# A change to a kernel

A Trainium2 kernel in Tile. Each change is traced through the code before it is run; then its result is given, and at the end why.

## The inputs

From the reference program:

~~~python
D_MODEL = 1024
BATCH = 1
SEQ = 256
DEPTH = 1
N_HEADS_A = 8
HEAD_DIM = 64
WIDTH_A = N_HEADS_A * HEAD_DIM
IDX_HEADS = 8
IDX_DIM = 64
TOPK_MAX = 256
N_HEADS_B = 8
WIDTH_B = N_HEADS_B * HEAD_DIM
N_BUCKETS = 32
MAX_DISTANCE = 128
PEER_HEADS = 8
N_KEYS = 128
N_EXPERTS = N_KEYS * N_KEYS
PEER_QDIM = 256
PEER_HALF = PEER_QDIM // 2
PEER_TOPK = 16
Q_BLOCK = 128
TOK_CHUNK = 128
EPS = 1e-6
IN_SPLIT_SIZES = (WIDTH_A, WIDTH_A, WIDTH_A,
                  IDX_HEADS * IDX_DIM, IDX_DIM, IDX_HEADS,
                  WIDTH_B, WIDTH_B, WIDTH_B,
                  D_MODEL, D_MODEL)
IN_WIDTH = 3 * WIDTH_A + IDX_HEADS * IDX_DIM + IDX_DIM + IDX_HEADS + 3 * WIDTH_B + 2 * D_MODEL
MEM_LEN = 256
CONV_CH = D_MODEL // 4
MOBA_WIDTH = D_MODEL // 2
N_MOBA_HEADS = MOBA_WIDTH // HEAD_DIM
GLA_WIDTH = D_MODEL // 4
N_GLA_HEADS = 4
GLA_DV = GLA_WIDTH // N_GLA_HEADS
GLA_DK = GLA_DV // 2
GLA_KEY_WIDTH = N_GLA_HEADS * GLA_DK
GLA_GATE_RANK = 16
GLA_CHUNK = 64
def setup_inputs(seed=0):
    out = dict(first_inputs(seed))
    for name, value in second_inputs(seed + 1).items():
        if name != "x":
            out[name + "_2"] = value
    return out
def setup_inputs(seed=0):
    import zlib
    import numpy as np
    out = dict(_drawn_inputs(seed))
    spreads = {}
    factors = {'b_ada': 3.869,
     'norm1_g': 3.13,
     'norm2_g': 2.907,
     'sc_conv_b_2': 6.102,
     'gla_b_gate_2': 8.0,
     'gla_norm_g_2': 4.015,
     'norm_xattn_g_2': 8.0,
     'norm_mem_g_2': 7.302,
     'ffn_conv_b_2': 23.552,
     'norm_ffn_g_2': 8.0}
    for name, (base, spread) in spreads.items():
        noise = np.random.default_rng([zlib.crc32(name.encode()), seed]).standard_normal(out[name].shape)
        drawn = base * np.exp(spread * noise) if base else spread * noise
        out[name] = __import__('jax').numpy.asarray(drawn.astype(out[name].dtype))
    for name, factor in factors.items():
        out[name] = (out[name] * factor).astype(out[name].dtype)
    return out
~~~

## The kernel

This version passes the check below. Parts that the changes do not touch are left out, as marked.

~~~python
import math
from contextlib import ExitStack
import numpy as np
import concourse.bass as bass
import concourse.tile as tile
from concourse import mybir
FT = mybir.dt.float32
FR = mybir.dt.float32r
BF = mybir.dt.bfloat16
U32 = mybir.dt.uint32
AF = mybir.ActivationFunctionType
OP = mybir.AluOpType
AX = mybir.AxisListType
PSUM = bass.MemoryType.PSUM
DRAM = bass.MemoryType.DRAM
T = 256
D = 1024
KT = 8
EPS = 1e-6
NEG = -3.0e38
TAKEN = -3.4e38
ORDER = "awawawawwawawawa"
STICKS = "01ggg0gg1g20gg1g3g2g3gg2gg3"
SPLIT = 4
FIRST = 2
N_PRE = (33, 37, 40)
ROUTE_PER = (1, 1, 2)
class Scratch:
    def __init__(self, flat):
        self.flat, self.at, self.names = flat, 0, {}
    def tile(self, shape, dtype, name=None, tag=None, bufs=1):
        key = (name, tuple(shape))
        views = self.names.setdefault(key, [])
        if len(views) < bufs:
            n = int(np.prod(shape[1:]))
            v = self.flat[:shape[0], self.at:self.at + n]
            self.at += n
            assert self.at <= self.flat.shape[1]
            if len(shape) == 3:
                v = v.rearrange("p (a b) -> p a b", b=shape[2])
            elif len(shape) == 4:
                v = v.rearrange("p (a b c) -> p a b c", b=shape[2], c=shape[3])
            views.append(v if dtype == FT else v.bitcast(dtype))
        else:
            views.append(views.pop(0))
        return views[-1]
class Turns:
    def __init__(self, scratch, turns):
        self.scratch, self.turns = scratch, turns
    def tile(self, shape, dtype, name=None, tag=None, bufs=None):
        return self.scratch.tile(shape, dtype, name="w_" + name, bufs=bufs or self.turns)
class Net:
    def __init__(self, ctx, tc, ap, dbg=None):
        self.ctx = ctx
        self.tc, self.nc, self.ap, self.dbg = tc, tc.nc, ap, dbg or (lambda *a: None)
        self.const = ctx.enter_context(tc.tile_pool(name="const", bufs=1))
        self.raw = ctx.enter_context(tc.tile_pool(name="raw", bufs=4))
        self.split_p = ctx.enter_context(tc.tile_pool(name="split", bufs=3))
        self.psp = ctx.enter_context(tc.tile_pool(name="ps", bufs=2, space=PSUM))
        self.hnp = ctx.enter_context(tc.tile_pool(name="hnp", bufs=1, side="right"))
        self.dram = ctx.enter_context(tc.tile_pool(name="dram", bufs=1, space=DRAM))
    def ps(self, shape, tag="mm"):
        return self.psp.tile(shape, FT, name="ps_" + tag, tag=tag, bufs={"acc": 4, "mm": 2, "sm": 2}[tag])
    def weights(self, src, eng="v", hl=None, behind=None):
        nc = self.nc
        raw = self.raw.tile([128, 1024], FT, name="wraw")
        nc.sync.dma_start(raw, src)
        h, l = hl or [self.split_p.tile([128, 1024], FR, name=n) for n in ("wh", "wl")]
        nc.scalar.activation(h, raw, AF.Copy)
        with self.tc.issue_after(behind.ins) if behind else ExitStack():
            (nc.vector if eng == "v" else nc.gpsimd).tensor_tensor(l, raw, h.bitcast(FT), op=OP.subtract)
        return h, l
    def hi_lo(self, name):
        return [self.hnp.tile([128, KT, T], FR, name=f"{name}{i}", tag=f"hn{i}") for i in range(2)]
    def split(self, h, l, src, chunk=512):
        nc = self.nc
        n = 1
        for s in src.shape[1:]:
            n *= s
        if len(src.shape) == 3:
            step = max(1, chunk // src.shape[2])
            for i in range(0, src.shape[1], step):
# ... lines 83 to 88 left out
    def split_scaled(self, h, l, src, g):
        nc = self.nc
        nc.scalar.activation(h, src, AF.Copy, scale=g)
        self.last_low = nc.vector.scalar_tensor_tensor(l, src, g, h.bitcast(FT), op0=OP.mult, op1=OP.subtract)
    def mm3(self, out, a, b, first, last, **kw):
        mm = self.nc.tensor.matmul
        mm(out, a[0], b[0], start=first, stop=False, **kw)
        mm(out, a[0], b[1], start=False, stop=False, **kw)
        self.last_mm = mm(out, a[1], b[0], start=False, stop=last, **kw)
    def fm_block(self, w, x, kts=KT, off=0, out=None):
        ps = self.ps([128, T]) if out is None else out
        for k in range(kts):
            o = off + k * 128
            self.mm3(ps, (w[0][:, o:o + 128], w[1][:, o:o + 128]), (x[0][:, k, :], x[1][:, k, :]),
                     k == 0, k == kts - 1)
        return ps
    def tm_block(self, src, x, ncol, engs, consume):
        per = 1024 // ncol
        ps = [self.ps([128, ncol], "acc") for _ in range(2)]
        for c in range(KT // per):
            w = self.weights(src[c], engs[c % 2])
            for i in range(per):
                k = c * per + i
                for tb in range(2):
                    t = slice(tb * 128, tb * 128 + 128)
                    self.mm3(ps[tb], (x[0][:, k, t], x[1][:, k, t]),
                             (w[0][:, i * ncol:(i + 1) * ncol], w[1][:, i * ncol:(i + 1) * ncol]),
                             k == 0, k == KT - 1)
        for tb in range(2):
            consume(tb, ps[tb])
    def exp_ln_table(self, after):
        with self.tc.issue_after(after.ins):
            i = self.nc.scalar.add_instruction(mybir.InstLoadActFuncSet(
                act_func_set_id=6, name=self.nc.get_next_instruction_name(), engine=mybir.EngineType.Activation))
        return i.ins
    def rsqrt(self, pool, out, ms, shape):
        nc = self.nc
        r = pool.tile(shape, FT, name="rs_r")
        with self.tc.issue_after(self.table):
            nc.scalar.activation(r, ms, AF.Ln)
            self.last_exp = nc.scalar.activation(r, r, AF.Exp, scale=-0.5)
        t = pool.tile(shape, FT, name="rs_t")
        nc.vector.tensor_mul(t, r, r)
        nc.vector.tensor_mul(t, t, ms)
        nc.vector.tensor_scalar(t, t, -0.5, 1.5, op0=OP.mult, op1=OP.add)
        nc.vector.tensor_mul(out, r, t)
    def squares(self, pool, tot, x, j, eng=None):
        nc = self.nc
        sq = pool.tile([128, T], FT, name="sq", bufs=4 if eng else 2) if j else tot
        nc.scalar.activation(sq, x[:, j], AF.Square)
        if j:
            (eng or nc.vector).tensor_tensor(tot, tot, sq, op=OP.add)
    def square_sum(self, tot):
        ps = self.ps([128, 2], "sm")
        for tb in range(2):
            self.last_sum = self.nc.tensor.matmul(ps[:, tb:tb + 1], tot[:, tb * 128:tb * 128 + 128],
                                                  self.ones[:, :1], start=True, stop=True)
        return ps
    def rstd(self, pool, ps):
        ms = pool.tile([128, 2], FT, name="ms")
        self.nc.vector.tensor_scalar(ms, ps, 1.0 / D, EPS, op0=OP.mult, op1=OP.add)
        r = pool.tile([128, 2], FT, name="rcol")
        self.rsqrt(pool, r, ms, [128, 2])
        return r
    def spread(self, pool, rc, name):
        nc = self.nc
        r = pool.tile([128, T], FT, name=name)
        dg = pool.tile([128, 2, 128], FT, name="diag")
        ps = self.ps([128, 2, 128], "sm")
        for tb in range(2):
            nc.vector.tensor_scalar(dg[:, tb], self.ident, rc[:, tb:tb + 1], None, op0=OP.mult)
            self.last_sum = nc.tensor.matmul(ps[:, tb], self.ones, dg[:, tb], start=True, stop=True)
        nc.scalar.activation(r, ps.rearrange("p a b -> p (a b)"), AF.Copy)
        return r
    def all_squares(self, pool, x, name):
        tot = pool.tile([128, T], FT, name=name)
        for j in range(KT):
            self.squares(pool, tot, x, j)
        return tot
    def constants(self):
        nc, c = self.nc, self.const
        self.relx = c.tile([128, 256], FT, name="relx")
        nc.gpsimd.iota(self.relx, pattern=[[1, 256]], base=-128, channel_multiplier=-1,
                       allow_small_or_imprecise_dtypes=True)
        diag = self.relx[:, 128:256]
        self.ident = c.tile([128, 128], FT, name="ident")
        nc.vector.tensor_scalar(self.ident, diag, 0.0, None, op0=OP.is_equal)
        self.ones = c.tile([128, 128], FT, name="ones")
        nc.vector.memset(self.ones, 1.0)
        self.io128 = c.tile([128, 128], FT, name="io128")
        nc.gpsimd.iota(self.io128, pattern=[[1, 128]], base=0, channel_multiplier=0,
                       allow_small_or_imprecise_dtypes=True)
        self.vecs = c.tile([128, 7, 8], FT, name="vecs")
        self.b_ada = c.tile([128, 48], FT, name="b_ada")
        self.mod = c.tile([128, 48], FT, name="mod")
        self.gs = c.tile([128, 2, 8], FT, name="gs")
    def load_cond(self, pool):
        nc = self.nc
        row = pool.tile([1, D], FT, name="crow")
        nc.sync.dma_start(row, self.ap["c"])
        self.cond = pool.tile([128, D], FT, name="cond")
        for z in range(2):
            cs = slice(512 * z, 512 * z + 512)
            ps = self.ps([128, 512], "mm")
            nc.tensor.matmul(ps, self.ones[0:1, :], row[:, cs], start=True, stop=True)
            self.last_act = nc.scalar.activation(self.cond[:, cs], ps, AF.Silu)
        self.condd = self.dram.tile([1, D], FT, name="condd")
        nc.scalar.dma_start(self.condd, self.cond[0:1, :])
    def ada_one(self, pool, j, w=None):
        nc = self.nc
        if w is None:
            w = self.raw.tile([128, D], FT, name="wraw")
        nc.sync.dma_start(w, self.ap["w_ada"][j])
        junk = pool.tile([128, D], FT, name="junk")
        self.last_ada = nc.vector.scalar_tensor_tensor(junk, w, 1.0, self.cond, op0=OP.mult, op1=OP.mult,
                                                       accum_out=self.mod[:, j:j + 1])
    def ada_end(self, j0, j1):
        self.nc.vector.tensor_add(self.mod[:, j0:j1], self.mod[:, j0:j1], self.b_ada[:, j0:j1])
    def adaln(self, pool, y, r):
        nc = self.nc
        hl = self.hi_lo("hn2")
        for k in range(KT):
            z = pool.tile([128, T], FT, name="hn", tag="yt", bufs=2)
            nc.vector.tensor_mul(z, y[:, k], r)
            shift = self.mod[:, 24 + k:25 + k]
            nc.scalar.activation(hl[0][:, k], z, AF.Identity, bias=shift)
            nc.vector.scalar_tensor_tensor(hl[1][:, k], z, shift, hl[0][:, k].bitcast(FT), op0=OP.add, op1=OP.subtract)
        return hl
    def first_mixer(self):
        nc, tc, ap = self.nc, self.tc, self.ap
        with ExitStack() as es:
            x1 = es.enter_context(tc.tile_pool(name="x1", bufs=1, side="right"))
            x = self.x = x1.tile([128, KT, T], FT, name="x")
            P = es.enter_context(tc.tile_pool(name="m1", bufs=1))
            A = es.enter_context(tc.tile_pool(name="m1a", bufs=1))
            self.cm = P.tile([128, 256], FT, name="cm")
            nc.vector.tensor_scalar(self.cm, self.relx, 0.0, NEG, op0=OP.is_gt, op1=OP.mult)
            self.lower = P.tile([128, 128], FT, name="lower")
            nc.vector.tensor_scalar(self.lower, self.relx[:, 128:], 0.0, None, op0=OP.is_lt)
            self.upper = P.tile([128, 128], FT, name="upper")
            nc.vector.tensor_scalar(self.upper, self.relx[:, 128:], 0.0, None, op0=OP.is_gt)
            self.load_cond(A)
            sq = P.tile([128, KT, T], FT, name="sqs", tag="bias1")
            for k in range(0, KT, 2):
                nc.sync.dma_start(x[:, k:k + 2], ap["x"][:, k:k + 2])
                nc.scalar.activation(sq[:, k:k + 2], x[:, k:k + 2], AF.Square)
# ... lines 235 to 242 left out
            r = P.tile([128, T], FT, name="rstd")
            n1 = Scratch(P.tile([128, 3 * T], FT, name="norm1", tag="kx"))
            ms = n1.tile([128, T], FT, name="ms")
            with tc.issue_after(pair.ins):
                self.ada_one(A, 8)
            with tc.issue_after(self.last_ada.ins):
                mean = nc.vector.tensor_scalar(ms, ps, 1.0 / D, EPS, op0=OP.mult, op1=OP.add)
            with tc.issue_after(mean.ins):
                self.ada_one(A, 0)
            with tc.issue_after(self.last_ada.ins):
                self.rsqrt(n1, r, ms, [128, T])
            bg = P.tile([128, KT], FT, name="bg")
            nc.vector.scalar_tensor_tensor(bg, self.b_ada[:, 8:16], 1.0, self.vecs[:, 0], op0=OP.add, op1=OP.mult)
            xr = P.tile([128, KT, T], FT, name="xr", tag="sga")
            for k in range(0, KT, 2):
                nc.gpsimd.tensor_tensor(xr[:, k:k + 2], x[:, k:k + 2], r[:, None, :].to_broadcast([128, 2, T]),
                                        op=OP.mult)
            hn = self.hi_lo("hn0")
            qi = P.tile([128, 4, T], FT, name="qi", tag="qx")
            ki = P.tile([128, T], FT, name="ki")
            wiT = P.tile([128, T], FT, name="wiT")
            ka = P.tile([128, 4, T], FT, name="ka", tag="kx")
            spare = [P.tile([128, 2, D], FR, name=f"w0{i}", tag=t) for i, t in enumerate(("pT0", "hm1"))]
            spare = [[t[:, i] for t in spare] for i in range(2)]
            spare += [[P.tile([128, D], FR, name="w0" + t, tag=t) for t in ts]
                      for ts in (("pT1", "bias0"), ("ya0", "ya1"), ("yb0", "yb1"), ("va", "vb"))]
            first = []
            def first_block():
                i = len(first)
                w = self.weights(ap["w_in"][i], "g", spare.pop() if spare else None)
                first.append((w, self.ps([128, T], "acc" if i < 4 else "mm" if i < 6 else "sm")))
                for k in range(known):
                    first_product(i, k)
            def first_product(i, k):
                w, ps = first[i]
                o = slice(k * 128, k * 128 + 128)
                self.mm3(ps, (w[0][:, o], w[1][:, o]), (hn[0][:, k], hn[1][:, k]), k == 0, k == KT - 1)
            known = 0
            low = None
            for e in ORDER:
                if e == "w":
                    first_block()
                    continue
                k = known
                if k:
                    self.ada_one(A, 8 + k)
                    if low:
                        low()
                    self.ada_one(A, k)
# ... lines 292 to 294 left out
                y = P.tile([128, T], FT, name="y1", bufs=2)
                for t in (hn[0][:, k], y):
                    nc.scalar.activation(t, xr[:, k], AF.Identity, scale=self.gs[:, 0, k:k + 1],
                                         bias=self.mod[:, k:k + 1])
                nc.vector.tensor_tensor(hn[1][:, k], y, hn[0][:, k].bitcast(FT), op=OP.subtract)
                for i in range(len(first)):
                    first_product(i, k)
                known += 1
            for i, (w, ps) in enumerate(first):
# ... lines 304 to 311 left out
            W = es.enter_context(tc.tile_pool(name="m1w", bufs=2))
            wsrc = ap["w_in"]
            nb = [8]
            todo = list(range(16, 40))
            def behind():
                if todo:
                    self.ada_one(A, todo.pop(0))
            def blk():
                w = self.weights(wsrc[nb[0]], "g")
                nb[0] += 1
                if nb[0] > 17:
                    behind()
                return self.fm_block(w, hn)
            def fm(name, n, scale=1.0):
                t = P.tile([128, n, T], FT, name=name, tag=name[0] + "x")
                for j in range(n):
                    self.last_copy = nc.scalar.activation(t[:, j], blk(), AF.Copy, scale=scale)
                return t
            def tm(name):
                t = P.tile([128, 2, 512], FT, name=name)
                self.tm_block(wsrc[nb[0]:nb[0] + 4], hn, 512, "gg",
                              lambda tb, ps: nc.scalar.activation(t[:, tb], ps, AF.Copy))
                nb[0] += 4
                return t
            wi = P.tile([128, 2, 8], FT, name="wi")
# ... lines 337 to 340 left out
            with tc.issue_after(qi_last.ins):
                bk = P.tile([32, 384], FT, name="bk")
                nc.scalar.dma_start(bk, ap["bucket"])
                rb = P.tile([32, 8], FT, name="rb")
# ... lines 345 to 347 left out
                rr = P.tile([8, 384], FT, name="rr")
                nc.vector.tensor_copy(rr, ps[:8])
                line = self.dram.tile([8, 384], FT, name="line")[:, :]
                nc.scalar.dma_start(line, rr)
                rows = self.dram.tile([128, 8 * 384], FT, name="rows")[:, :]
                nc.scalar.dma_start(rows, bass.AP(tensor=line.tensor, offset=line.offset, ap=[[0, 128], [1, 8 * 384]]))
                bias = []
                for tb in range(2):
                    n = 128 * (tb + 1)
                    b = P.tile([128, 8, n], FT, name=f"bias{tb}")
                    nc.scalar.dma_start(b, bass.AP(tensor=rows.tensor, offset=rows.offset + 255 - 128 * tb,
                                                   ap=[[8 * 384 - 1, 128], [384, 8], [1, n]]))
                    bias.append(b)
            sel = []
            for tb in range(2):
                n = 128 * (tb + 1)
                cm = self.cm[:, 256 - n:]
                acc = P.tile([128, n], FT, name=f"acc{tb}")
                def add(h0, ps):
                    rel = W.tile([128, 512], FT, name="rel")
                    nh = ps.shape[1]
                    rv = rel[:, :nh * n].rearrange("p (a b) -> p a b", b=n)
                    nc.scalar.activation(rv, ps, AF.Relu)
                    for i in range(nh):
                        h = h0 + 2 * i
                        nc.vector.scalar_tensor_tensor(acc, rv[:, i], wi[:, tb, h:h + 1], cm if h == 0 else acc,
                                                       op0=OP.mult, op1=OP.add)
                self.scores(qi, ki, tb, n, slice(0, 4), add)
                m8 = W.tile([128, 8], FT, name="m8")
# ... lines 377 to 380 left out
                nc.vector.tensor_add(acc, acc, cm)
                sel.append(acc)
            self.dbg("sel1", sel[1])
            nc.scalar.activation(ka[:, 3], blk(), AF.Copy)
            qa = fm("qa", 4)
            va = tm("va")
            def dsa(tb, lg, hs, ps):
                d = lg[:, hs]
                nc.vector.scalar_tensor_tensor(d, ps, 0.125, d, op0=OP.mult, op1=OP.add)
                nc.vector.tensor_add(d, d, sel[tb][:, None, :].to_broadcast(list(ps.shape)))
                return d
            steps = self.probs(P, qa, ka, 8, True, bias, dsa)
# ... lines 393 to 395 left out
            ya = [P.tile([128, 4, T], FR, name=f"ya{i}") for i in range(2)]
# ... lines 397 to 399 left out
            yb = [P.tile([128, 4, T], FR, name=f"yb{i}") for i in range(2)]
            sg = [P.tile([128, 8, T], FT, name=nm) for nm in ("sga", "sgb")]
# ... lines 402 to 420 left out
            for j2 in range(4):
                wa = self.weights(ap["w_proj"][2 * j2], "g")
                wb = self.weights(ap["w_proj"][2 * j2 + 1])
                for i in range(2):
                    j = 2 * j2 + i
                    pa = self.fm_block(wa, ya, 4, i * 512)
                    m = W.tile([128, T], FT, name="m")
                    nc.vector.tensor_mul(m, pa, sg[0][:, j])
                    pb = self.fm_block(wb, yb, 4, i * 512)
                    m2 = W.tile([128, T], FT, name="m2")
# ... lines 431 to 433 left out
            tot = P.tile([128, T], FT, name="tot")
            gs = self.gs[:, 1]
            nc.vector.scalar_tensor_tensor(gs, self.mod[:, 32:40], 1.0, self.vecs[:, 1], op0=OP.add, op1=OP.mult)
            y2 = P.tile([128, KT, T], FT, name="y2", tag="sga")
            for j in range(8):
                ps = self.fm_block(self.weights(ap["w_out"][j]), mg)
                nc.vector.scalar_tensor_tensor(x[:, j], ps, self.mod[:, 16 + j:17 + j], x[:, j],
                                               op0=OP.mult, op1=OP.add)
# ... lines 442 to 444 left out
            self.xd = self.dram.tile([128, KT, T], FT, name="xd")
# ... lines 446 to 449 left out
    def scores(self, q, k, tb, n, pairs, consume):
        per = min(512 // n, pairs.stop - pairs.start)
        for g in range(pairs.start, pairs.stop, per):
            pss = [self.ps([128, per, n], "acc") for _ in range(2)]
            for i in range(per):
                for p in range(2):
                    s = slice(64 * p, 64 * p + 64)
                    kk = k[s, g + i, :n] if len(k.shape) == 3 else k[s, :n]
                    self.nc.tensor.matmul(pss[p][:, i], q[s, g + i, tb * 128:tb * 128 + 128], kk, start=True, stop=True)
            for p in range(2):
                consume(2 * g + p, pss[p])
    def probs(self, P, q, k, H, causal, lgs, logits, scale=None, ready=None):
        nc = self.nc
        dst = (P.tile([128, H, T], FT, name="pT0"), P.tile([128, H, 128 if causal else T], FT, name="pT1"))
        todo = []
        sts = [P.tile([128, 3, H], FT, name=f"st{tb}") for tb in range(2)]
        def group(tb, h0, ps):
# ... lines 467 to 482 left out
            if ready is None:
                todo.append((tb, hs))
            elif h0 % 2:
                todo.append((tb, slice(h0 - 1, h0 + 1)))
        for g in [slice(0, H // 2)] if ready is None else [slice(i, i + 1) for i in range(H // 2)]:
            if ready is not None:
# ... lines 489 to 492 left out
        for z, (tb, hs) in enumerate(todo):
            lg = lgs[tb]
            sbs = lg.shape[2] // 128
            hl = range(H)[hs]
            t = self.ps([128, sbs, len(hl), 128], "sm" if ready is None or z % 2 == 0 else "mm")
            for sb in range(sbs):
                for i, h in enumerate(hl):
# ... lines 500 to 507 left out
    def attend(self, W, y, pT, v, H, scale=None):
# ... lines 509 to 511 left out
        for hp in range(H // 2):
            ps = self.ps([128, T], "sm")
            for p in range(2):
                h = 2 * hp + p
                s = slice(64 * p, 64 * p + 64)
                nc.tensor.matmul(ps[s], v[:, 0, 64 * h:64 * h + 64], p0[:, h], start=True, stop=False,
                                 skip_group_check=True)
                nc.tensor.matmul(ps[s, off:], v[:, 1, 64 * h:64 * h + 64], p1[:, h], start=False, stop=True,
                                 skip_group_check=True)
            self.split(y[0][:, hp], y[1][:, hp], ps)
    def stick(self, W, hp, qb, kb, vb, yb):
        nc = self.nc
        zs = []
        for p in range(2):
# ... lines 526 to 528 left out
            self.last_mm = nc.tensor.matmul(z[:, 256:], kb[s, hp, 128:], qb[s, hp, 128:], start=True, stop=True)
            zs.append(z)
        yield
        az = W.tile([128, 2, 384], FT, name="az")
        lb = W.tile([128, 2, 384], FT, name="lb")
        l1 = W.tile([128, 2, 384], FT, name="l1")
# ... lines 535 to 541 left out
        def diag(t):
            return t.rearrange("q p (a b) -> q p a b", b=128)[:, :, 0::2, :]
        up = self.upper[:, None, None, :].to_broadcast([128, 2, 2, 128])
        nc.vector.tensor_mul(diag(l1), diag(l1), up)
        yield
        pss = []
        for p in range(2):
            ps = self.ps([128, 384], "sm")
            nc.tensor.matmul(ps, self.lower, l1[:, p], start=True, stop=False, skip_group_check=True)
            self.last_mm = nc.tensor.matmul(ps[:, 128:256], self.ones, l1[:, p, 256:], start=False, stop=True,
                                            skip_group_check=True)
            pss.append(ps)
        yield
        for p in range(2):
# ... lines 556 to 559 left out
        ps = self.ps([128, T], "sm")
        for p in range(2):
            s = slice(64 * p, 64 * p + 64)
            h = 2 * hp + p
            nc.tensor.matmul(ps[s], vb[:, 0, 64 * h:64 * h + 64], lb[:, p, :256], start=True, stop=False,
                             skip_group_check=True)
            self.last_mm = nc.tensor.matmul(ps[s, 128:], vb[:, 1, 64 * h:64 * h + 64], lb[:, p, 256:], start=False,
                                            stop=True, skip_group_check=True)
        yield
        self.split(yb[0][:, hp], yb[1][:, hp], ps)
    def peer(self):
        nc, tc, ap = self.nc, self.tc, self.ap
        hn = self.hn2
        P = self.ctx.enter_context(tc.tile_pool(name="p1", bufs=1))
        with ExitStack() as es:
            W = es.enter_context(tc.tile_pool(name="p1w", bufs=2))
            big = P.tile([128, 128, T], FT, name="big")
            flat = big.rearrange("p a b -> p (a b)")
            tail = Scratch(flat[:, 16384:])
            def carve(name, *shape, dtype=FT):
                return tail.tile([128, *shape], dtype, name=name)
            q = carve("q", 16, T)
            sk = carve("sk", 16, 128)
            nc.scalar.dma_start(sk, ap["sub_keys"])
            ws = [self.weights(ap["peer_wq"][j], "g") for j in range(FIRST)]
            pss = [self.ps([128, T], "acc") for _ in range(FIRST)]
            for k in range(KT):
                o = slice(k * 128, k * 128 + 128)
                for ps, w in zip(pss, ws):
                    self.mm3(ps, (w[0][:, o], w[1][:, o]), (hn[0][:, k], hn[1][:, k]), k == 0, k == KT - 1)
            for j in range(16):
                ps = pss[j] if j < FIRST else self.fm_block(self.weights(ap["peer_wq"][j]), hn)
                nc.scalar.activation(q[:, j], ps, AF.Copy)
            io = self.io128
            iB = [P.tile([128, T], BF, name=f"iB{c}") for c in range(2)]
            gB = [P.tile([128, T], BF, name=f"gB{z}") for z in range(3)]
            io4 = P.tile([128, 128, 4], BF, name="io4")
            nc.gpsimd.tensor_copy(io4, io[:, :, None].to_broadcast([128, 128, 4]))
            s_all = [carve(f"s{tb}", 16, 128) for tb in range(2)]
            cand = carve("cand", 8, 16, 16)
# ... lines 600 to 608 left out
            def topk(tb):
# ... lines 610 to 624 left out
                v4 = v16.rearrange("p (h c) k -> p h c k", c=2)
                nc.vector.tensor_tensor(cand, v4[:, :, 0, :, None].to_broadcast([128, 8, 16, 16]),
                                        v4[:, :, 1, None, :].to_broadcast([128, 8, 16, 16]), op=OP.add)
                cf = cand.rearrange("p h a b -> p h (a b)")
                for h in range(8):
# ... lines 630 to 640 left out
                for c in range(2):
                    nc.vector.tensor_tensor(eq, io[:, None, :16].to_broadcast([128, 128, 16]),
                                            pf[:, c, :, None].to_broadcast([128, 128, 16]), op=OP.is_equal)
                    nc.vector.tensor_tensor(prod.rearrange("p (h k) j -> p h k j", h=8),
                                            eq.rearrange("p (h k) j -> p h k j", h=8),
                                            i16f[:, :, c, None, :].to_broadcast([128, 8, 16, 16]), op=OP.mult)
                    nc.vector.tensor_reduce(ie[:, c], prod, axis=AX.X, op=OP.add)
                g = ie[:, 2].rearrange("p (h k) -> p h k", h=8)
                nc.vector.tensor_tensor(g, top, top[:, :, 0:1].to_broadcast([128, 8, 16]), op=OP.subtract)
            def exps():
                with tc.issue_after(self.last_act.ins):
                    for ie in ies:
                        nc.scalar.activation(ie[:, 2], ie[:, 2], AF.Exp)
            def gates(tb):
                ie = ies[tb]
                g = ie[:, 2].rearrange("p (h k) -> p h k", h=8)
                st = P.tile([128, 8], FT, name="gst")
# ... lines 658 to 672 left out
            def u_block(e, t, eng):
                ps = self.fm_block(self.weights(ap["peer_u"][e], eng), hn, out=self.ps([128, T], ("mm", "acc", "acc")[e % 3]))
                if t:
                    g = W.tile([128, T], FT, name="gelu", bufs=1)
                    self.last_act = nc.scalar.activation(g[:, :t], ps[:, :t], AF.Gelu)
                    nc.vector.tensor_mul(big[:, e, :t], big[:, e, :t], g[:, :t])
                if t < T:
                    self.last_act = nc.scalar.activation(big[:, e, t:], ps[:, t:], AF.Gelu)
            def route(t, n):
                shape = [128, 2, 128, 4]
                def spread(x, t):
                    x = x[:, t:t + 8].rearrange("p (g t) -> p g t", t=4)
                    return x[:, :, None, :].to_broadcast(shape)
                def onehot(name, a, x, op):
                    o = W.tile(shape, BF, name=name)
                    nc.vector.tensor_tensor(o, a, spread(x, t), op=op)
                    return o
# ... lines 690 to 721 left out
            def v_coef(e):
                c = W.tile([128, 2, T], FR, name="c", tag=("oa", "ob0", "ob1")[e % 3])
                self.split(c[:, 0], c[:, 1], big[:, e])
                return c
            def v_part(e, j, c, w):
                self.mm3(acc[j // 2][:, j % 2], (w[0][:, 128 * j:128 * j + 128], w[1][:, 128 * j:128 * j + 128]),
                         (c[:, 0], c[:, 1]), e == 0 and j % 2 == 0, e == 127, skip_group_check=True)
            for e in range(126):
                if e == 64:
                    self.cond = late.tile([128, D], FT, name="cond")
# ... lines 732 to 734 left out
                    x = self.x = late.tile([128, KT, T], FT, name="x")
# ... lines 736 to 738 left out
                if e == 96:
                    self.ada_end(40, 48)
                    g23 = late.tile([128, 2, 8], FT, name="g23")
                    nc.vector.tensor_mul(g23[:, 0], self.vecs[:, 2], self.vecs[:, 3])
                    nc.vector.tensor_mul(g23[:, 1], g23[:, 0], self.mod[:, 40:48])
                    xg = self.xg = late.tile([128, KT, T], FT, name="xg")
# ... lines 745 to 763 left out
    def xg_split(self, pool, x, g, name, tag=None):
        nc = self.nc
        hl = [pool.tile([128, KT, T], FR, name=f"{name}{i}", tag=tag[i] if tag else f"{name}{i}") for i in range(2)]
        for k in range(0, KT, 2):
            y = pool.tile([128, 2, T], FT, name="xgt", tag="yt", bufs=2)
            for i in range(2):
                nc.vector.tensor_scalar(y[:, i], x[:, k + i], self.vecs[:, g, k + i:k + i + 1], None, op0=OP.mult)
            self.split(hl[0][:, k:k + 2], hl[1][:, k:k + 2], y)
        return hl
    def second_mixer(self):
# ... lines 774 to 776 left out
        kv = self.late.tile([128, 4, T], FT, name="memkv")
# ... lines 778 to 780 left out
        P = self.late
        W = Turns(P, 2)
# ... lines 783 to 786 left out
        def load():
            i = nb[0]
            nb[0] += 1
            return self.weights(wsrc[i], "g"), i
        def project(behind=None):
            w, i = load()
            ps = self.ps([128, T], ("mm", "acc", "acc")[i % 3])
            with tc.issue_after(behind.ins) if behind else ExitStack():
                return self.fm_block(w, hl, out=ps)
# ... lines 796 to 798 left out
        t = [P.tile([128, T], FT, name=f"t{i}") for i in range(2)]
        fg2 = P.tile([128, 8], FT, name="fg2")
        nc.vector.tensor_mul(fg2, self.vecs[:, 2], self.vecs[:, 2])
        for j in range(KT):
            sq = W.tile([128, T], FT, name="sq", bufs=3)
# ... lines 804 to 810 left out
        m1 = P.tile([128, 2], FT, name="ms1")
        m2 = P.tile([128, 2], FT, name="ms2")
        rc = P.tile([128, 2], FT, name="rc3")
        rc1 = P.tile([128, 2], FT, name="rc1")
# ... lines 815 to 822 left out
        r8 = P.tile([128, 2, T], FT, name="r8")
        nc.vector.tensor_scalar(r8[:, 0], r, 0.125, None, op0=OP.mult)
        nc.vector.tensor_scalar(r8[:, 1], r, 32 ** -0.5, None, op0=OP.mult)
        def blk(dst, rs):
            ps = ahead.pop(0) if ahead else project()
            nc.vector.tensor_mul(dst, ps[:dst.shape[0]], rs[:dst.shape[0]])
        def fm(name, n, rs):
            t = P.tile([128, n, T], FT, name=name)
            for j in range(n):
                blk(t[:, j], rs)
            return t
        def tm(name):
            t = P.tile([128, 2, 512], FT, name=name)
            self.tm_block(wsrc[nb[0]:nb[0] + 4], hl, 512, "gg",
                          lambda tb, ps: nc.scalar.activation(t[:, tb], ps, AF.Identity, scale=rc[:, tb:tb + 1]))
            nb[0] += 4
            return t
        relm = P.tile([128, 256], FT, name="relm")
        nc.vector.tensor_scalar(relm, self.relx, 0.0, -1.0e30, op0=OP.is_gt, op1=OP.mult)
        nc.vector.tensor_add(relm, relm, self.relx)
        Y = es.enter_context(tc.tile_pool(name="m2y", bufs=1))
        y = [Y.tile([128, KT, T], FR, name=f"y2{i}") for i in range(2)]
        lr = P.tile([16, T], FT, name="lr")
# ... lines 846 to 852 left out
        k = P.tile([128, 4, T], FT, name="mk")
# ... lines 854 to 858 left out
        def moba(tb, lg, hs, ps):
            n = lg.shape[2]
            for i, h in enumerate(range(hs.start, hs.stop, 2)):
                nc.vector.scalar_tensor_tensor(lg[:, h], relm[:, 256 - n:], 2.0 ** -(h + 1), ps[:, i],
                                               op0=OP.mult, op1=OP.add)
            return lg[:, hs]
        steps = self.probs(P, q, k, 8, True, [P.tile([128, 8, 128 * (tb + 1)], FT, name=f"mlg{tb}") for tb in range(2)],
# ... lines 866 to 872 left out
        cw = P.tile([128, 2, 4], FT, name="cw")
        nc.scalar.dma_start(cw, ap["sc_conv"])
        V = Turns(Scratch(self.xg.rearrange("p a b -> p (a b)")), 2)
        for j in range(2):
            ub = V.tile([128, T + 2], FT, name="ub")
            cc = V.tile([128, T], FT, name="cc")
# ... lines 879 to 883 left out
            cbt = V.tile([128, T], FT, name="cbt")
# ... lines 885 to 896 left out
    def conv(self, out, ub, w):
        nc = self.nc
        nc.vector.tensor_scalar(out, ub[:, 0:T], w[:, 0:1], w[:, 3:4], op0=OP.mult, op1=OP.add)
        for j in (1, 2):
            nc.vector.scalar_tensor_tensor(out, ub[:, j:j + T], w[:, j:j + 1], out, op0=OP.mult, op1=OP.add)
    def gla(self, P, W, y, lr, gq, gk):
        nc, ap = self.nc, self.ap
        L = Scratch(P.flat[:, :2 * D])
        gw = P.tile([16, 128], FT, name="gw")
        nc.scalar.dma_start(gw, ap["gla_w"])
        gb = P.tile([128, 1], FT, name="gb")
        nc.scalar.dma_start(gb, ap["gla_b"])
        gn = P.tile([128, 64], FT, name="gn")
        nc.scalar.dma_start(gn, bass.AP(tensor=ap["gla_g"].tensor, offset=ap["gla_g"].offset, ap=[[0, 128], [1, 64]]))
        ps = self.ps([128, T], "sm")
        nc.tensor.matmul(ps, gw, lr, start=True, stop=True)
        az = P.tile([128, T], FT, name="gaz")
        b = P.tile([128, T], FT, name="gcum")
        nc.scalar.activation(az, ps, AF.Abs, bias=gb)
        nc.scalar.activation(az, az, AF.Exp, scale=-1.0)
        nc.scalar.activation(az, az, AF.Ln, bias=1.0)
        nc.vector.tensor_scalar(b, ps, gb, 0.0, op0=OP.add, op1=OP.min)
        nc.vector.tensor_sub(az, b, az)
        keep = P.tile([128, T], FT, name="gkeep")
# ... lines 921 to 924 left out
        eb = P.tile([128, T], FT, name="geb")
        qd = P.tile([128, T], FT, name="gqd")
        kd = P.tile([128, T], FT, name="gkd")
        ke = P.tile([128, T], FT, name="gke")
        nc.scalar.activation(eb, b, AF.Exp, scale=i16)
        nc.scalar.activation(kd, b, AF.Exp, scale=-i16)
        bl = P.tile([128, 4], FT, name="gbl")
# ... lines 932 to 939 left out
        ps = self.ps([128, 2, 128], "sm")
        for tb in range(2):
            nc.tensor.transpose(ps[:, tb], ke[:, tb * 128:tb * 128 + 128], self.ident)
        keT = P.tile([128, 2, 128], FT, name="gkeT")
        nc.vector.tensor_copy(keT, ps)
        S = []
        for n in range(3):
# ... lines 947 to 949 left out
            s = P.tile([128, T], FT, name=f"gS{n}")
# ... lines 951 to 959 left out
        msk = P.tile([128, 64], FT, name="gmask")
        nc.vector.tensor_scalar(msk[:64], self.relx[:64, 128:192], 0.0, None, op0=OP.is_ge)
        nc.vector.tensor_scalar(msk[64:], self.relx[64:, 192:256], 0.0, None, op0=OP.is_ge)
        at = P.tile([128, 2, 4, 64], FT, name="gat")
# ... lines 964 to 987 left out
        sq = L.tile([128, 8, 64], FT, name="gsq")
        pov = po.rearrange("p a h e -> p (a h) e")
        nc.scalar.activation(sq, pov, AF.Square)
        ms = P.tile([128, 8], FT, name="gms")
        nc.vector.tensor_reduce(ms, sq, axis=AX.X, op=OP.add)
        nc.vector.tensor_scalar(ms, ms, 1.0 / 64, EPS, op0=OP.mult, op1=OP.add)
        rs = P.tile([128, 8], FT, name="grs")
        self.rsqrt(P, rs, ms, [128, 8])
        o = L.tile([128, 8, 64], FT, name="go")
        nc.vector.tensor_tensor(o, pov, rs[:, :, None].to_broadcast([128, 8, 64]), op=OP.mult)
        nc.vector.tensor_tensor(o, o, gn[:, None, :].to_broadcast([128, 8, 64]), op=OP.mult)
        sg = L.tile([128, 2, 256], FT, name="gsg")
# ... lines 1000 to 1007 left out
        ps = self.ps([128, 2, T], "sm")
# ... lines 1009 to 1013 left out
    def mem_prep(self, P):
        nc, ap = self.nc, self.ap
        mem = P.tile([128, KT, T], FT, name="mem", tag="bias1")
        nc.scalar.dma_start(mem, ap["mem"])
        rc = P.tile([128, 2], FT, name="mrc")
        nc.vector.tensor_copy(rc, self.rstd(P, self.square_sum(self.all_squares(P, mem, "tot"))))
        hl = self.xg_split(P, mem, 5, "hm", ("pT0", "hm1"))
        return hl, self.spread(P, rc, "mrstd"), rc
    def mem_kv(self, P, mem):
        nc, ap = self.nc, self.ap
        hl, r, rc = mem
        k = P.tile([128, 2, T], FT, name="mk0", tag="qx")
        v = P.tile([128, 2, T], FT, name="mv0", tag="kx")
# ... lines 1027 to 1031 left out
        self.kvd = self.dram.tile([2, 128, 2, T], FT, name="kvd")
        nc.scalar.dma_start(self.kvd[0], k)
        nc.scalar.dma_start(self.kvd[1], v)
    def next_norm(self):
        return self.hi_lo("nh"), self.norms.tile([128, T], FT, name="nt")
    def add_norm(self, x, j, ps, g, hl, tot, eng=None):
        nc, N = self.nc, self.norms
        nc.vector.tensor_add(x[:, j], ps, x[:, j])
        self.split_scaled(hl[0][:, j], hl[1][:, j], x[:, j], self.vecs[:, g, j:j + 1])
        self.squares(N, tot, x, j, eng)
    def xattn(self):
        nc, tc, ap = self.nc, self.tc, self.ap
        x = self.x
        P = Scratch(self.late.flat[:, 8208:16384])
        W = Turns(P, 2)
        hl, tot = self.h4
        q = P.tile([128, 2, T], FT, name="xq")
        ws = [self.weights(ap["xq"][j], "g") for j in range(2)]
        nrc = P.tile([128, 2, 2], FT, name="nrc")
        def ready(j):
            with tc.issue_after(self.last_sum.ins) if j else ExitStack():
                ps = self.fm_block(ws[j], hl)
            nc.vector.tensor_copy(q[:, j], ps)
            if j == 0:
                rc = self.rstd(P, self.square_sum(tot))
                nc.vector.tensor_scalar(nrc[:, 0], rc, 0.125, None, op0=OP.mult)
                nc.vector.tensor_scalar(nrc[:, 1], rc, -0.125, None, op0=OP.mult)
        *_, p = self.probs(P, q, self.mk, 4, False, [P.tile([128, 4, T], FT, name=f"xlg{tb}") for tb in range(2)],
                           lambda tb, lg, hs, ps: ps, nrc, ready)
        Y = self.fr = self.ctx.enter_context(tc.tile_pool(name="fr", bufs=3))
        y = [Y.tile([128, 2, T], FR, name=f"xy{i}", bufs=1) for i in range(2)]
# ... lines 1063 to 1070 left out
    def ffn(self):
        nc, tc, ap = self.nc, self.tc, self.ap
        x = self.x
        NB = 22
        P = Scratch(self.late.flat[:, 16384:])
        W = Turns(P, 3)
        Y = self.fr
        hl, tot = self.h5
        cw = P.tile([128, 2 * NB, 4], FT, name="fcw")
        nc.scalar.dma_start(cw, ap["ffn_conv"])
        fg = P.tile([128, D], FT, name="fg")
        nc.scalar.dma_start(fg, bass.AP(tensor=ap["final_g2"].tensor, offset=ap["final_g2"].offset,
                                        ap=[[0, 128], [1, D]]))
        xt = P.tile([128, 2, D], FT, name="xt")
        ubs = []
        for i in range(4):
            ub = P.tile([128, T + 2], FT, name=f"fub{i}")
# ... lines 1088 to 1090 left out
        def product(i, z, tag, behind=None):
            w = self.weights(ap["ffn_up"][2 * i + z], "vg"[z ^ (i < 2)], behind=behind)
            return self.fm_block(w, hl, out=self.ps([128, T], tag))
        def up(i, early=()):
            uc = []
            for z in range(2):
# ... lines 1097 to 1099 left out
                o = W.tile([128, T], FT, name=f"fo{z}")
                self.conv(o, ub, cw[:, 2 * i + z])
                uc.append(o)
            s = W.tile([128, T], FT, name="fs")
            self.last_act = nc.scalar.activation(s, uc[0], AF.Silu)
            nc.vector.tensor_mul(s, s, uc[1])
            c = [Y.tile([128, T], FR, name=f"fc{z}") for z in range(2)]
            self.split(c[0], c[1], s)
            return c
        def down(i, c, w, tb, z):
            K = 64 if i == NB - 1 else 128
            t = slice(tb * 128, tb * 128 + 128)
            cs = slice(512 * z, 512 * z + 512)
            self.mm3(acc[tb][z], (c[0][:K, t], c[1][:K, t]), (w[0][:K, cs], w[1][:K, cs]), i == 0, i == NB - 1)
        def transpose_x(tb):
            for j0 in range(0, 8, 4):
                ps = self.ps([128, 4, 128], "sm")
                for j in range(4):
                    nc.tensor.transpose(ps[:, j], x[:, j0 + j, tb * 128:tb * 128 + 128], self.ident)
                nc.scalar.activation(xt[:, tb, j0 * 128:j0 * 128 + 512], ps.rearrange("p a b -> p (a b)"), AF.Copy)
# ... lines 1120 to 1137 left out
        xf = P.tile([128, 2, D], FT, name="xf")
        for tb in range(2):
            ss = W.tile([128, 4], FT, name="oss")
            for z in range(2):
# ... lines 1142 to 1145 left out
                jk = W.tile([128, 512], FT, name="ojk")
# ... lines 1147 to 1158 left out
    def run(self):
        self.constants()
        self.first_mixer()
        self.peer()
        self.second_mixer()
        self.xattn()
        self.ffn()
def _fm(w, cols):
    k = w.shape[0] // 128
    b = w[:, cols].reshape(k, 128, len(cols) // 128, 128)
    return b.transpose(2, 1, 0, 3).reshape(len(cols) // 128, 128, k * 128)
def _tm(w, cols):
    per = 1024 // len(cols)
    b = w[:, cols].reshape(8 // per, per, 128, len(cols))
    return b.transpose(0, 2, 1, 3).reshape(8 // per, 128, 1024)
def _col(v):
    return v.reshape(-1, 128).T
def _bucket():
    n = np.clip(255 - np.arange(384), 0, None)
    nf = np.maximum(n, 1).astype(np.float32)
    large = 16 + (np.log(nf / np.float32(16)) / np.float32(math.log(128 / 16)) * np.float32(16)).astype(np.int32)
    b = np.where(n < 16, n, np.minimum(large, 31))
    return (np.arange(32)[:, None] == b[None, :]).astype(np.float32)
# ... lines 1182 to 1233 left out
def kernel(**inputs):
    import concourse.bacc as bacc
    from concourse.bass_utils import run_bass_kernel_spmd
    arrays = prepare(inputs)
    nc = bacc.Bacc("TRN2", target_bir_lowering=False, num_devices=1)
    ap = {k: nc.dram_tensor(f"in_{k}_dram", a.shape, mybir.dt.from_np(a.dtype), kind="ExternalInput").ap()
          for k, a in arrays.items()}
    ap["out"] = nc.dram_tensor("out_0_dram", (T, D), FT, kind="ExternalOutput").ap()
    with tile.TileContext(nc) as tc, ExitStack() as ctx:
        Net(ctx, tc, ap).run()
    r = run_bass_kernel_spmd(nc, [{f"in_{k}_dram": a for k, a in arrays.items()}], core_ids=[0])
    return r.results[0]["out_0_dram"].reshape(1, T, D)
~~~

## The check

Each version is built for the chip and then run in the instruction-level simulator with its race detector on. The run must end, and the outputs must be finite and agree with the reference within bounds. A version can fail by a data race, a semaphore race, a deadlock, NaN or inf, wrong values, a read of memory that it has not written, or a refusal by the build. The simulator fills memory that was never written with NaN and refuses most reads of bytes that still belong to an earlier tile. Tile gives a tile its slot at its first write; tiles of one tag take their slots in the order in which the code first writes them, while other ready work may be reordered; a deadlock over slots is found when the kernel is built.

## Change 1, to the kernel above

~~~diff
--- before.py
+++ after.py
@@ -19,7 +19,9 @@
 EPS = 1e-6
 NEG = -3.0e38
 TAKEN = -3.4e38
-ORDER = "awawawawwawawawa"
+ORDER = "wawawawawwawawawa"[1:]
+LOWS = "gvgvgvgv"
+N_XR = 1
 STICKS = "01ggg0gg1g20gg1g3g2g3gg2gg3"
 SPLIT = 4
 FIRST = 2
@@ -243,20 +245,20 @@
             r = P.tile([128, T], FT, name="rstd")
             n1 = Scratch(P.tile([128, 3 * T], FT, name="norm1", tag="kx"))
             ms = n1.tile([128, T], FT, name="ms")
+            rows = Scratch(P.tile([128, 2 * D], FT, name="ada0", tag="sgb"))
+            def ada_row(j):
+                self.ada_one(A, j, rows.tile([128, D], FT, name="ada", bufs=2))
             with tc.issue_after(pair.ins):
-                self.ada_one(A, 8)
+                ada_row(8)
             with tc.issue_after(self.last_ada.ins):
                 mean = nc.vector.tensor_scalar(ms, ps, 1.0 / D, EPS, op0=OP.mult, op1=OP.add)
             with tc.issue_after(mean.ins):
-                self.ada_one(A, 0)
+                ada_row(0)
             with tc.issue_after(self.last_ada.ins):
                 self.rsqrt(n1, r, ms, [128, T])
             bg = P.tile([128, KT], FT, name="bg")
             nc.vector.scalar_tensor_tensor(bg, self.b_ada[:, 8:16], 1.0, self.vecs[:, 0], op0=OP.add, op1=OP.mult)
             xr = P.tile([128, KT, T], FT, name="xr", tag="sga")
-            for k in range(0, KT, 2):
-                nc.gpsimd.tensor_tensor(xr[:, k:k + 2], x[:, k:k + 2], r[:, None, :].to_broadcast([128, 2, T]),
-                                        op=OP.mult)
             hn = self.hi_lo("hn0")
             qi = P.tile([128, 4, T], FT, name="qi", tag="qx")
             ki = P.tile([128, T], FT, name="ki")
@@ -269,26 +271,41 @@
             first = []
             def first_block():
                 i = len(first)
-                w = self.weights(ap["w_in"][i], "g", spare.pop() if spare else None)
+                w = self.weights(ap["w_in"][i], LOWS[i], spare.pop() if spare else None)
                 first.append((w, self.ps([128, T], "acc" if i < 4 else "mm" if i < 6 else "sm")))
                 for k in range(known):
-                    first_product(i, k)
-            def first_product(i, k):
+                    first_product(i, k, 0)
+                    lows.append((i, k))
+            def first_product(i, k, low):
                 w, ps = first[i]
                 o = slice(k * 128, k * 128 + 128)
-                self.mm3(ps, (w[0][:, o], w[1][:, o]), (hn[0][:, k], hn[1][:, k]), k == 0, k == KT - 1)
+                if low:
+                    nc.tensor.matmul(ps, w[1][:, o], hn[0][:, k], start=False, stop=k == KT - 1)
+                else:
+                    for j in range(2):
+                        nc.tensor.matmul(ps, w[0][:, o], hn[j][:, k], start=k + j == 0, stop=False)
             known = 0
-            low = None
+            lows = []
+            def flush():
+                for i, k in lows:
+                    first_product(i, k, 1)
+                lows.clear()
             for e in ORDER:
                 if e == "w":
                     first_block()
+                    if len(first) == N_XR:
+                        for k in range(0, KT, 2):
+                            self.last_xr = nc.gpsimd.tensor_tensor(xr[:, k:k + 2], x[:, k:k + 2], r[:, None, :].to_broadcast([128, 2, T]),
+                                                    op=OP.mult)
                     continue
                 k = known
                 if k:
-                    self.ada_one(A, 8 + k)
-                    if low:
-                        low()
-                    self.ada_one(A, k)
+                    if k == 2:
+                        rows = Scratch(P.tile([128, 2 * D], FT, name="ada1", tag="bias1"))
+                    if k == 4:
+                        rows = Scratch(P.tile([128, 2 * D], FT, name="ada2", tag="sgb"))
+                    ada_row(8 + k)
+                    ada_row(k)
                 self.ada_end(k, k + 1)
                 nc.vector.scalar_tensor_tensor(self.gs[:, 0, k:k + 1], self.mod[:, 8 + k:9 + k], self.vecs[:, 0, k:k + 1],
                                                bg[:, k:k + 1], op0=OP.mult, op1=OP.add)
@@ -297,8 +314,11 @@
                     nc.scalar.activation(t, xr[:, k], AF.Identity, scale=self.gs[:, 0, k:k + 1],
                                          bias=self.mod[:, k:k + 1])
                 nc.vector.tensor_tensor(hn[1][:, k], y, hn[0][:, k].bitcast(FT), op=OP.subtract)
+                flush()
                 for i in range(len(first)):
-                    first_product(i, k)
+                    first_product(i, k, 0)
+                for i in range(len(first)):
+                    first_product(i, k, 1)
                 known += 1
             for i, (w, ps) in enumerate(first):
                 if i < 4:
~~~

### Trace

1. Hunks in order.
 - Constants: `ORDER` becomes a sliced literal; `LOWS` and `N_XR = 1` are new.
 - Rows: `rows = Scratch(P.tile([128, 2 * D], ...tag="sgb"))` and `ada_row` replace the `wraw` slots for the `w_ada` loads. The four `nc.gpsimd.tensor_tensor(xr[:, k:k + 2], ...)` writes are removed from their old place.
 - Blocks: `weights` takes `LOWS[i]`. `first_product` gets `low`, `lows` is a list of pending pairs, and `flush` drains it. The `xr` writes come back inside the `"w"` branch under `if len(first) == N_XR:`. `rows` is rebound at k = 2 (tag `bias1`) and k = 4 (tag `sgb`).
 - Tail of the "a" step: `flush()`, then the high products, then the low products into the PSUM tiles `first[i][1]`.

2. The literal. `"wawawawawwawawawa"` has 17 characters: w a w a w a w a w w a w a w a w a. The slice `[1:]` drops the leading w and leaves a w a w a w a w w a w a w a w a, 16 characters with eight a's and eight w's. This equals the old `ORDER`. `LOWS[i]` is indexed by i = 0..7 and has eight characters, so no index error arises. The first event of the loop is therefore "a", not "w".

3. The scratch rows. Do two live loads share bytes? `Scratch.tile` with `bufs=2` creates a view at 0 on the first call and one at 1024 on the second, filling 2 * D = 2048 exactly, so `assert self.at <= self.flat.shape[1]` holds.
 - k = 0 uses both views (j = 8, then j = 0). k = 1 rotates through the same two with j = 9 and 1. A reload overwrites bytes that an earlier `scalar_tensor_tensor` reads, an access within one tile that Tile tracks.
 - At k = 2 a new `Scratch` starts empty in `bias1`; at k = 4 another starts in `sgb`, and k = 4..7 rotate there.
 - `ada_row` looks `rows` up when called, so the rebinding takes effect. The later `rows = self.dram.tile(...)` comes after every call in the loop, and the later ada loads use `self.ada_one(A, todo.pop(0))` without `rows`.

4. Can the shared tags hold up a slot? `sqs` holds `bias1` first, and its squares feed the sum whose `ps` gives `mean`, well before k = 2. Its remaining readers are in left-out lines. `ada0` in `sgb` has its last reader at k = 1, and `ada2` is first written at k = 4. The later `sga`/`sgb` pair and `bias1` come after the loop in code order. 2 * D fp32 is 8192 bytes per partition, the same as [8, 256] fp32 in `sqs` and `sg`, so the slots do not grow. Nothing here waits on itself.

5. The accumulation flags. For i = 0, the first "w" comes when `known` = 1: `first_product(0, 0, 0)` issues j = 0 with `start=k + j == 0` true and j = 1 with start false, then (0, 0) goes on `lows`.
 - On the next "a" (k = 1), `flush()` issues `w[1]` times `hn[0][:, 0]` with stop false, then the highs of k = 1, then its low.
 - The middle pair "ww" gives i = 3 and i = 4 at known = 4: each appends (i, 0..3), and the following "a" drains all eight.
 - The last event is "a" with k = 7, so `lows` is empty at the end, and the last matmul of each i is the low of k = 7 with `stop=k == KT - 1` true.
 The three products of `mm3` per (i, k) are all present, and each group has exactly one start, issued first. For a group alone in its bank, as each is here, the PSUM page of the Trainium skill puts `first_mm` on the first matmul of the group and on no later one; that is kept, and the tile per i is chosen as before.

6. The engine for the low part. `LOWS = "gvgvgvgv"` sends odd i to `nc.vector.tensor_tensor(l, raw, h.bitcast(FT), op=OP.subtract)`. All operands are in SBUF, which is legal on either engine, and the producer of `h` is the `activation` in the same helper.

7. The moved writes of `xr`: who writes the bytes before the first read? `xr = P.tile([128, KT, T], FT, name="xr", tag="sga")` only names the tile. In the changed code its sole writer is `self.last_xr = nc.gpsimd.tensor_tensor(xr[:, k:k + 2], ...)`, inside `if e == "w":` after `first_block()` and only when `len(first) == 1`.
 By step 2 the first event is "a". With `known` = 0 it skips `if k:`, does `ada_end(0, 1)` and the `gs` product, then runs
 `nc.scalar.activation(t, xr[:, k], AF.Identity, scale=self.gs[:, 0, k:k + 1], bias=self.mod[:, k:k + 1])` with k = 0, for `t` = `hn[0][:, 0]` and `t` = `y`.
 At that point `first` is empty, so the `"w"` branch has not run once. Both activations read `xr[:, 0]`, 256 fp32 on each of 128 partitions, with no earlier write in the program.

8. Could some line close this? The three lines left out of the printed loop body lie between `self.ada_one(A, k)` and `y = P.tile(...)`. The diff context shows exactly `self.ada_end(k, k + 1)` and the two lines of the `gs` product there, so no `xr` write hides in them. Could scheduling put the write first? Dependencies come from the order in which the code issues instructions: the read precedes the write, so the only edge between them is read-before-write, which holds the write back. Reordering cannot repair it.

9. The trip after that: event 2 is "w", `len(first)` becomes 1, and all four `xr` writes are issued. From k = 1 on, `xr[:, k]` is written before its read. Only k = 0 is affected, but it enters `hn[0][:, 0]` and `hn[1][:, 0]`, and so every projection.

10. What shows first? The tile has no slot until its first write, and the read comes earlier. Either the read is refused as unwritten, or it takes whatever lies in `sga`: bytes that no printed earlier tile wrote, which the simulator fills with NaN. A refusal at build time is possible too, since a tile is read before it has a slot; the printed lines do not decide that.

11. Weighing. The row scratch, the tags, the accumulation order and the `LOWS` split all hold. The read of `xr[:, 0]` in the first "a" precedes every write of those bytes on every schedule. The forecast is failure by a read of never-written memory, with a build refusal or a NaN as the less likely labels for the same fault.

Verdict before the run: it reads memory that it has not written, or goes out of bounds (chance of passing: 3 in 100).

### Result

The version read memory that it had not written, or went out of bounds.

~~~text
RuntimeError: Attempt to read data for sbuf tensor xr_148 (id: 27) accessed memory that's uninitialized
~~~

## Trying a fix

Step 7 found this fault. The tensor in the message, `xr_148`, is the tile `xr`: the first "a" of `ORDER` reads `xr[:, 0]` before the "w" that makes `len(first)` equal `N_XR` = 1. The repair must put one "w" first while keeping eight of each.

~~~diff
--- before.py
+++ after.py
@@ -20,5 +20,5 @@
 NEG = -3.0e38
 TAKEN = -3.4e38
-ORDER = "wawawawawwawawawa"[1:]
+ORDER = "wawawawawawawawa"
 LOWS = "gvgvgvgv"
 N_XR = 1
~~~

The first "w" now writes all of `xr` before any "a" reads it. The string holds eight w's and eight a's, so `LOWS`, the spare tiles and the PSUM tiles keep their counts, and the last "a" still closes each group. Block 0 starts with nothing in `lows`. The new risks are slot waits around `wraw` and the shared tags, reached with blocks 0 to 3 issued one step earlier. They look small. Chance of passing: 86 in 100.

The patched version passed the check.

The pass confirms that one "w" ahead of the first "a" closes the read, and no second fault showed; the patched version was not run on a chip. The patch cures the fault. It gives up the adjacent "ww", moving one of that pair to the front. A leading "w" is not the only repair, as the text before the patch had it: hoisting the `xr` writes above `for e in ORDER` would also do, but would give up their place behind block 0.

## Why change 1 failed

The removed loop over `xr[:, k:k + 2]` stood before `for e in ORDER` and protected the first read in the passing kernel. The rule that decides the case is in the check: a version fails if it reads memory that it has not written.

A chip would be harmed too (not run): the code sets no order that writes `xr` first, so both activations would take whatever bytes lay there and carry them into `hn` and every projection.

The trace in hindsight. The forecast was right, with the right cause. Step 7 decided it, on step 2's expansion of the string; step 8 rightly ruled out a hidden writer, since the diff context shows the three omitted lines. Recounted: 17 characters, 16 after the slice, eight "a" and eight "w"; `known` = 4 at i = 3 and 4; 8192 bytes for the row scratch. Step 10 left open a build refusal or a NaN; the message settles it as an uninitialized read. Step 4 left the readers of `sqs` to omitted lines. The patched version passed with the row scratch, the split products and `LOWS` unchanged.

To carry over. When a tile's only writes move into a conditional branch of an event loop, expand the event string, slice included, and check that the branch runs before the first event that reads the tile.
